# A change to a kernel

A Trainium2 kernel in Tile for eight cores. Each change is traced through the code before it is run; then its result is given, and at the end why.

## The inputs

From the reference program:

~~~python
D_MODEL = 2048
BATCH = 1
SEQ = 256
DEPTH = 1
HEAD_DIM = 128
ROPE_THETA = 10000.0
Q_BLOCK = 128
NEG_INF = -1e30
FOX_HEADS = 6
NSA_HEADS = 4
CMP_LEN = 32
CMP_STRIDE = 16
CMP_HIDDEN = 256
SLC_LEN = 64
SLC_TOPN = 16
WIN = 512
SLC_FORCE = 1e4
DSA_HEADS = 6
DSA_KV_RANK = 256
IDX_HEADS = 16
IDX_DIM = 64
IDX_TOPK_MAX = 256
D_FF = ((8 * D_MODEL + 3 * 256 - 1) // (3 * 256)) * 256
PLE_DIM = 256
ALPHA = (2 * DEPTH) ** 0.25
BETA = (8 * DEPTH) ** -0.25
IN_COLS = sum(w for _, w in SPLITS)
kernel_name = 'hybrid_fox_nsa_dsa_deepnorm'
_drawn_inputs = setup_float32
def setup_float32(seed: int = 0) -> dict:
    key = jax.random.key(0)
    ks = jax.random.split(key, 24)
    L, D = DEPTH, D_MODEL
    cw = CMP_LEN * HEAD_DIM
    def nrm(k, shape, s):
        return jax.random.normal(k, shape, jnp.float32) * s
    return {
        'x': nrm(ks[0], (BATCH, SEQ, D), 1.0),
        'p': nrm(ks[1], (DEPTH, BATCH, SEQ, PLE_DIM), 1.0),
        'w_in': nrm(ks[2], (L, D, IN_COLS), D ** -0.5),
        'fox_f_bias': 3.0 + nrm(ks[3], (L, FOX_HEADS), 0.5),
        'nsa_pe_k': nrm(ks[4], (L, CMP_LEN, HEAD_DIM), 0.1),
        'nsa_pe_v': nrm(ks[5], (L, CMP_LEN, HEAD_DIM), 0.1),
        'nsa_cmp_k1': nrm(ks[6], (L, cw, CMP_HIDDEN), cw ** -0.5),
        'nsa_cmp_k2': nrm(ks[7], (L, CMP_HIDDEN, HEAD_DIM), CMP_HIDDEN ** -0.5),
        'nsa_cmp_v1': nrm(ks[8], (L, cw, CMP_HIDDEN), cw ** -0.5),
        'nsa_cmp_v2': nrm(ks[9], (L, CMP_HIDDEN, HEAD_DIM), CMP_HIDDEN ** -0.5),
        'dsa_kv_norm': 1.0 + nrm(ks[10], (L, DSA_KV_RANK), 0.02),
        'dsa_kv_up': nrm(ks[11], (L, DSA_KV_RANK, 2 * HEAD_DIM), DSA_KV_RANK ** -0.5),
        'w_br_fox': nrm(ks[12], (L, FOX_HEADS * HEAD_DIM, D), (FOX_HEADS * HEAD_DIM) ** -0.5),
        'w_br_nsa': nrm(ks[13], (L, NSA_HEADS * HEAD_DIM, D), (NSA_HEADS * HEAD_DIM) ** -0.5),
        'w_br_dsa': nrm(ks[14], (L, DSA_HEADS * HEAD_DIM, D), (DSA_HEADS * HEAD_DIM) ** -0.5),
        'w_out': nrm(ks[15], (L, D, D), BETA * D ** -0.5),
        'ln1_g': 1.0 + nrm(ks[16], (L, D), 0.02),
        'ln1_b': nrm(ks[17], (L, D), 0.02),
        'w_ffn_in': nrm(ks[18], (L, D, 2 * D_FF), BETA * D ** -0.5),
        'w_ffn_out': nrm(ks[19], (L, D_FF, D), BETA * D_FF ** -0.5),
        'ln2_g': 1.0 + nrm(ks[20], (L, D), 0.02),
        'ln2_b': nrm(ks[21], (L, D), 0.02),
        'w_ple_in': nrm(ks[22], (L, PLE_DIM, D), BETA * PLE_DIM ** -0.5),
        'w_ple_gate': nrm(ks[23], (L, D, D), D ** -0.5),
    }
def setup_float32(seed=0):
    import zlib
    import numpy as np
    out = dict(_drawn_inputs(seed))
    spreads = {}
    factors = {'nsa_pe_k': 8.0,
     'nsa_pe_v': 7.818,
     'nsa_cmp_k1': 3.347,
     'nsa_cmp_k2': 3.238,
     'dsa_kv_norm': 8.0,
     'ln1_g': 8.341,
     'ln1_b': 8.123,
     'ln2_g': 8.657,
     'ln2_b': 8.327,
     'fox_f_bias': 3.867}
    for name, (base, spread) in spreads.items():
        noise = np.random.default_rng([zlib.crc32(name.encode()), seed]).standard_normal(out[name].shape)
        drawn = base * np.exp(spread * noise) if base else spread * noise
        out[name] = jnp.asarray(drawn.astype(out[name].dtype))
    for name, factor in factors.items():
        out[name] = (out[name] * factor).astype(out[name].dtype)
    return out
def setup_inputs():
    return {k: jnp.asarray(v).astype(jnp.bfloat16) for k, v in setup_float32(0).items()}
~~~

## The kernel

This version passes the check below. Parts that the changes do not touch are left out, as marked.

~~~python
import numpy as np
import ml_dtypes
import concourse.bass as bass
from concourse import mybir
BF = mybir.dt.bfloat16
F32 = mybir.dt.float32
I32 = mybir.dt.int32
ALU = mybir.AluOpType
ACT = mybir.ActivationFunctionType
AX = mybir.AxisListType
ALL8 = ("core_a", "core_b", "hbm")
NEG = -1e30
ALPHA = 2.0 ** 0.25
S = 256
D = 2048
FF = 704
# ... lines 17 to 28 left out
def _rope(pos, dim):
# ... lines 30 to 34 left out
    cc = np.concatenate([c, c] * reps, 0)
    ss = np.concatenate([-s, s] * reps, 0)
    return cc.astype(np.float32), ss.astype(np.float32)
def _consts():
    bf = np.zeros((128, 1700), np.float32)
    off = {}
# ... lines 41 to 45 left out
        off[name] = (pos, n)
# ... lines 47 to 121 left out
def kernel(tc, ins, outs):
    nc = tc.nc
    out = outs[0]
    pid = nc.sync.partition_id()
    vpid = nc.vector.partition_id()
    cb, off, ccb, cf, ccf, cg = _consts()
# ... lines 128 to 131 left out
    d_ccf = nc.inline_tensor(ccf, name="c_coref32")
    d_slots = nc.inline_tensor(SLOTS, name="c_slots")
    V, A, T, G, SP = nc.vector, nc.scalar, nc.tensor, nc.gpsimd, nc.sync
    with tc.sbuf_pool(name="sb", bufs=1) as sb, tc.psum_pool(name="ps", bufs=8) as ps:
        def sbt(shape, dt, name, tag=None):
            return sb.tile(shape, dt, name=name, tag=tag or name)
        def pst(shape, dt, name):
            return ps.tile(shape, dt, name=name, tag="b")
        bufE = sbt([128, 4128], BF, "bufE")
        e2 = bufE[:, 0:4096].rearrange("p (r j t) -> p r j t", r=8, j=2)
        xT = sbt([128, 16, 256], BF, "xT")
        iq = sbt([128, 8, 32], F32, "iq")
        hs = sbt([64, 8, 15], BF, "hs")
        v1 = sbt([128, 8, 2, 128], BF, "v1")
        q1 = sbt([128, 8, 2, 32], BF, "q1")
# ... lines 147 to 153 left out
        rs = [bufB[:, 2048 * a:2048 * a + 2048].rearrange("p (r j t) -> p r j t", r=8, j=2) for a in range(2)]
        h2all = [bufA[:, 2048 * a:2048 * a + 2048].rearrange("p (r m t) -> p r m t", r=8, m=2) for a in range(2)]
        oal = [xT[:, 8 * a:8 * a + 8, :] for a in range(2)]
# ... lines 157 to 164 stand in the diff
                chain.append(i)
            return i
        cbt = sbt([128, cb.shape[1]], BF, "cbt")
        cft = sbt([128, cf.shape[1]], F32, "cft")
        cgt = sbt([128, cg.shape[1]], BF, "cgt")
        cfx = sbt([128, 432], F32, "cfx")
        flx = sbt([128, 2, 96], F32, "flx")
        xt = sbt([128, 2, D], BF, "xt", tag="xtok")
        xv = ins["x"][0].rearrange("(t p) d -> p t d", p=128)
        win = ins["w_in"][0].rearrange("(k p) c -> p k c", p=128)
        wik = sbt([128, 16, 80], BF, "wik")
        wiq = sbt([128, 2, 16, 128], BF, "wiq", tag="WC")
        wp2 = sbt([128, 16, 256], BF, "wp2", tag="WB")
        wp1 = sbt([128, 16, 256], BF, "wp1", tag="WA")
        wg = [sbt([128, 16, 256], BF, f"wg{b}") for b in range(3)]
        ccbt = sbt([128, 336], BF, "ccbt")
        ccft = sbt([128, 129], F32, "ccft")
# ... lines 182 to 184 left out
        kvg = sbt([128, 2], BF, "kvg")
        kup = sbt([128, 2, 256], BF, "kup")
        fb = sbt([6, 1], BF, "fb")
# ... lines 188 to 192 left out
        wfi = sbt([128, 16, 2, FF], BF, "wfi")
        ET = mybir.EngineType
        MS = tc.manual_schedule(engines={ET.PE, ET.DVE, ET.Activation, ET.SP, ET.Pool})
        with tc.collective(replica_groups=[list(range(8))], shared_outs=shared, sems=22) as cc, MS:
            sems = list(cc.sems)
            def bcast(sem, dst, src, repeat=None, rearrange=None):
                kw = dict(repeat=repeat) if repeat else dict(rearrange=rearrange)
                return cc.remote_dma_broadcast_einops(dst, src, remote_sem=sem, **kw)
            def C(name, p=128):
                o, n = off[name]
                return cbt[0:p, o:o + n]
# ... lines 204 to 210 left out
            A.dma_start(out=xt[:, :, 1024:1536], in_=xv[:, :, 1024:1536])
            A.dma_start(out=xt[:, :, 1536:2048], in_=xv[:, :, 1536:2048])
            A.dma_start(out=wik[:], in_=win[:, :, 5650:5730])
            A.dma_start(out=cbt[:, 128:], in_=d_cb[:, 128:])
            col = [SP.value_load(d_slots[bass.ds(pid, 1), j:j + 1], min_val=0, max_val=11874 - 256) for j in range(4)]
            for h in range(2):
                load(wiq[:, 0, 8 * h:8 * h + 8], win[:, 8 * h:8 * h + 8, bass.ds(col[0], 128)], 0)
# ... lines 218 to 224 stand in the diff
            load(pe[0:32, :], ins["nsa_pe_k"][0], 0)
            load(pe[32:64, :], ins["nsa_pe_v"][0], 0)
            load(kvg[:], ins["dsa_kv_norm"][0].rearrange("(k p) -> p k", p=128), 0)
            load(kup[:], ins["dsa_kv_up"][0].rearrange("(k p) c -> p k c", p=128), 0)
            load(cgt[:], d_cg[:, :], 0)
            for h in range(2):
                load(wiq[:, 1, 8 * h:8 * h + 8], win[:, 8 * h:8 * h + 8, bass.ds(col[3], 128)])
# ... lines 232 to 239 left out
            load(w2[32:64], ins["nsa_cmp_v2"][0].rearrange("(r p) d -> p r d", p=32), 0)
            load_wg(1)
            load_wg(2)
            for i, n in enumerate(["ln1_g", "ln1_b", "ln2_g", "ln2_b"]):
                load(lnr[16 * i:16 * i + 16, :], ins[n][0].rearrange("(k p) -> k p", p=128), 0)
            load(xo[:], xv[:, :, bass.ds(pid * 256, 256)], 0)
            load(pt[:], ins["p"][0, 0].rearrange("(t p) c -> p t c", p=128), 0)
# ... lines 247 to 302 stand in the diff
            gw = pst([128, 4], F32, "gw")
            for hh in range(4):
                T.matmul(gw[32 * hh:32 * hh + 32, :], ziq[64:80, :], cfx[64:80, 416 + 4 * hh:420 + 4 * hh], start=True, stop=True, tile_position=(64, 32 * hh))
# ... lines 306 to 310 left out
            V.tensor_tensor(ikr[:], ikt[:, 0, :], ikt[:, 1, :], ALU.add)
            gws = sbt([128, 4], F32, "gws")
            V.tensor_copy(gws[:], gw[:])
            zk = sbt([128, 2, 256], BF, "zk")
            i_k = 0
# ... lines 316 to 321 stand in the diff
            iqt = sbt([128, 2, 8, 32], F32, "iqt")
            V.tensor_tensor(iqt[:, 0], iq[:], ccft[:, 64:96].unsqueeze(1).broadcast_to([128, 8, 32]), ALU.mult)
# ... lines 324 to 332 stand in the diff
                lo = 64 * hf
                for u in range(2):
                    T.matmul(ip[:, u, :], iqr[lo:lo + 64, 4 * u:4 * u + 4, :], ikr[lo:lo + 64, :], start=True, stop=True, tile_position=(lo, 0))
# ... lines 336 to 352 stand in the diff
            scw = sbt([32, 256], F32, "scw")
            V.tensor_tensor(scw[:], scp[:], ccbt[0:32, 0:256], ALU.add)
            def topk():
                m8 = sbt([32, 8], F32, "m8")
                for _ in range(8):
                    V.max(m8[:], scw[:])
# ... lines 359 to 361 left out
                V.tensor_scalar(scw[:], scw[:], -2.0e38, NEG, ALU.is_gt, ALU.mult)
                yield
                V.tensor_tensor(drhs[0:32, :], scw[:], ccbt[0:32, 0:256], ALU.add)
                yield
            tk_it = topk()
# ... lines 367 to 398 stand in the diff
                for kt in range(16):
                    T.matmul(zpv[:, t, :], xT[:, kt, t * 128:(t + 1) * 128], wiq[:, 1, kt, :], start=(kt == 0), stop=(kt == 15))
            A.copy(zv[:], zpv[:])
            i_v = bcast(sems[3], v1[:], zv[:], repeat="R p t f -> S p R t f")
            kt1 = scr[:, 0:1024].rearrange("p (c a b) -> p c a b", c=2, a=2)
            kt0 = scr[:, 1024:1536].rearrange("p (a b) -> p a b", a=2)
            tk()
# ... lines 406 to 448 stand in the diff
            T.matmul(qrp[:], C("perm128"), q1r, start=True, stop=True)
            kdr = sbt([128, 256], BF, "kdr")
            tk()
            V.tensor_tensor(kdr[:].rearrange("p (t k) -> p t k", t=2), kt0[:, 0, :].rearrange("p (t k) -> p t k", t=2), rb[:], ALU.mult)
            qt = sbt([128, 2, 10, 32], F32, "qt")
            tk()
# ... lines 455 to 465 left out
            cc.wait_inc(sems[3], i_v, acquire=[v1[:]])
# ... lines 467 to 480 left out
            fa = sbt([6, 2, 256], F32, "fa")
# ... lines 482 to 504 left out
            def strans(pe_, P, n, name, ev):
                tp = pst([128, n, 2, P], BF, name + "tp")
                for i in range(n):
                    for kt in range(2):
                        T.transpose(tp[:, i, kt, :], pe_[:, i, kt * 128:(kt + 1) * 128], C("ident", P)[:, 0:P])
                pT = sbt([128, n, 2, P], BF, name + "pT")
                ev(pT[:], tp[:])
                return pT
            tk()
# ... lines 514 to 523 stand in the diff
                T.matmul(ds_[:, i, :], qr[:, 3 * i:3 * i + 3, :], kdr[:], start=False, stop=True)
            nmD = smax(ds_, 96, 2, "ds")
            pD, smD = sexp(ds_, nmD, 96, 2, "ds")
# ... lines 527 to 544 left out
            A.activation(hx[:, 2], hx[:, 1], ACT.Tanh, scale=0.7978845608028654)
            V.reciprocal(smD[:], smD[:])
            snorm(pD, smD, 2)
            hsnd = sbt([64, 15], BF, "hsnd")
            V.scalar_tensor_tensor(hsnd[:], hx[:, 2], 1.0, hx[:, 0], ALU.add, ALU.mult)
# ... lines 550 to 556 stand in the diff
            oT = sbt([128, 16, 32], BF, "oT")
            od = pst([128, 2, 96], F32, "od")
            for i in range(2):
                for kt in range(2):
                    T.matmul(od[:, i, :], vd[:, kt, :], pTd[:, i, kt, :], start=(kt == 0), stop=(kt == 1))
            A.copy(oT[:, 10:16, :].rearrange("p h q -> p (h q)"), od[:].rearrange("p a b -> p (a b)"))
            i_d = bcast(sems[5], oD, oT[:, 10:16, :], repeat="R p h q -> S p R h q")
# ... lines 564 to 569 left out
            i_f = bcast(sems[6], oF, oT[:, 0:6, :], repeat="R p h q -> S p R h q")
            cc.wait_inc(sems[4], i_h, acquire=[hs[:]])
# ... lines 572 to 582 left out
            T.matmul(kcr[:], C("perm128"), kcs[:], start=True, stop=True)
            kct = sbt([128, 2, 15], F32, "kct")
            V.tensor_tensor(kct[:, 0, :], kcs[:], cgt[:, 512:527], ALU.mult)
            V.tensor_tensor(kct[:, 1, :], kcr[:], cgt[:, 527:542], ALU.mult)
            kcc = sbt([128, 15], BF, "kcc")
            V.tensor_tensor(kcc[:], kct[:, 0, :], kct[:, 1, :], ALU.add)
# ... lines 589 to 594 stand in the diff
            csm = sbt([128, 1], F32, "csm")
            A.activation(cpe[:], csc[:], ACT.Exp, bias=cnm[:], accum_out=csm[:])
            V.reciprocal(csm[:], csm[:])
            V.tensor_scalar(cpe[:], cpe[:], csm[:], gsg[:, 0:1], ALU.mult, ALU.mult)
            ctp = pst([15, 128], BF, "ctp")
            T.transpose(ctp[:], cpe[:], C("ident"))
            cpT = sbt([15, 128], BF, "cpT")
            V.tensor_copy(cpT[:], ctp[:])
            on = pst([128, 128], F32, "on")
            for i in range(2):
# ... lines 605 to 613 stand in the diff
            for n, o, cnt in [("w_br_dsa", 10, 6), ("w_br_fox", 0, 6), ("w_br_nsa", 6, 4)]:
                v = ins[n][0].rearrange("(h p) c -> p h c", p=128)
                for h in range(0, cnt, cnt // 2):
                    load(wbr[:, o + h:o + h + cnt // 2], v[:, h:h + cnt // 2])
            wo = sbt([128, 16, 256], BF, "wo", tag="WA")
            wov = ins["w_out"][0].rearrange("(k p) c -> p k c", p=128)
            for i in range(4):
                load(wo[:, 4 * i:4 * i + 4], wov[:, 4 * i:4 * i + 4])
            wfiv = ins["w_ffn_in"][0].rearrange("(k p) c -> p k c", p=128)
# ... lines 623 to 629 stand in the diff
            wfo = [t[:, i] for t in (wfA, wfB, wfC) for i in range(2)]
            G.memset(wfC[64:128, 1, :], 0.0)
            for k in range(6):
                n = 128 if k < 5 else 64
                for hh in range(2):
                    load(wfo[k][0:n, hh * 1024:hh * 1024 + 1024], ins["w_ffn_out"][0, k * 128:k * 128 + n, hh * 1024:hh * 1024 + 1024])
            wpg = sbt([128, 16, 256], BF, "wpg", tag="wg0")
# ... lines 637 to 643 left out
            lno = sbt([128, 4, 2], F32, "lno")
            V.tensor_copy(lno[:], lnc[:, :, bass.ds(vpid * 2, 2)])
            cc.wait_inc(sems[5], i_d, acquire=[oD])
            cc.wait_inc(sems[6], i_f, acquire=[oF])
            cc.wait_inc(sems[7], i_n, acquire=[oN])
# ... lines 649 to 652 left out
            for a in range(2):
                for b, o_, lo, cnt in ((2, oD, 10, 6), (0, oF, 0, 6), (1, oN, 6, 4)):
# ... lines 655 to 662 left out
                    if b == 1:
                        V.tensor_tensor(mb[:, a], mx[:, a], mt_[:, a], ALU.add)
                        i_m[a] = bcast(sems[8 + a], mall[a], mb[:, a], repeat="R p m t -> S p R m t")
# ... lines 666 to 685 left out
            for a in range(2):
                cc.wait_inc(sems[8 + a], i_m[a], acquire=[mall[a]])
            onesf = sbt([8, 128], F32, "onesf", tag="drhs")
            G.memset(onesf[:], 1.0)
            hb = sbt([128, 2, 2, 128], BF, "hb", tag="zs0")
            def ln_send(h, gi, a, dst, sem, ext, nm, defer=False):
                hsd = sbt([128, 2, 130], BF, f"hsd{a}", tag=("fxp", "nsp")[a])
                n = 130 if ext else 128
                if ext:
                    V.tensor_copy(hsd[:, :, 128], lno[:, gi, :])
                    V.tensor_copy(hsd[:, :, 129], lno[:, gi + 1, :])
                for m in range(2):
                    V.tensor_scalar(hsd[:, m, 0:128], h[:, m, :], lno[:, gi, m:m + 1], None, ALU.mult)
                i1 = bcast(sems[sem], dst, hsd[:, :, 0:n], repeat="R p m t -> S p R m t")
                if defer:
                    return i1, None
                return i1, ln_stat_send(h, a, sem, nm)
            def ln_stat_send(h, a, sem, nm):
                A.copy(hb[:, 0], h)
                A.activation(hb[:, 1], h, ACT.Square)
                sp_ = pst([1, 2, 128], F32, "sp_")
                for m in range(2):
                    T.matmul(sp_[:], C("ones")[:, 0:1], hb[:, :, m, :], start=(m == 0), stop=(m == 1))
                ss = sbt([1, 256], F32, f"ss{a}", tag=("zik", "iqr")[a])
                V.tensor_copy(ss[:], sp_[:].rearrange("p a b -> p (a b)"))
                return bcast(sems[sem + 2], st[nm][:], ss[:], repeat="R p f -> S (R p) f")
            hp1 = sbt([128, 2, 2, 128], F32, "hp1", tag="iqt")
            i_l = []
            for a in range(2):
                op_ = pst([128, 2, 128], F32, "op_")
                for m in range(2):
                    for kt in range(16):
                        T.matmul(op_[:, m, :], wo[:, kt, m * 128:(m + 1) * 128], mall[a][:, kt // 2, kt % 2, :], start=(kt == 0), stop=(kt == 15))
                V.scalar_tensor_tensor(hp1[:, a], op_[:], 0.5, ax[:, a], ALU.mult, ALU.add)
# ... lines 720 to 726 stand in the diff
            ah = sbt([128, 2, 2, 128], F32, "ah", tag="cft")
            ag = sbt([128, 2, 2], F32, "ag")
            V.tensor_scalar(ag[:], lno[:, 0:2, :], ALPHA, None, ALU.mult)
            def ln1_stats(a):
                cc.wait_inc(sems[12 + a], i_l[a][1], acquire=[st[a][:]])
                sp_ = pst([128, 2, 128], F32, "stp")
                T.matmul(sp_[:], onesf[:], st[a][:].rearrange("p (a b) -> p a b", a=2), start=True, stop=True)
                V.tensor_scalar(mu1[:, a], sp_[:, 0, :], 1.0 / D, None, ALU.mult)
                V.tensor_tensor(rs1[:, a], mu1[:, a], mu1[:, a], ALU.mult)
                V.scalar_tensor_tensor(rs1[:, a], sp_[:, 1, :], 1.0 / D, rs1[:, a], ALU.mult, ALU.subtract)
                A.activation(rs1[:, a], rs1[:, a], ACT.Sqrt, bias=eps6[:, 1:2])
                V.reciprocal(rs1[:, a], rs1[:, a])
# ... lines 739 to 744 left out
            def ffn_in(a, i):
                n = 130 if a == 0 else 128
                p = pst([128, 2, 130], F32, "fp")
                if i < 5:
                    for ab in range(2):
                        for kt in range(16):
                            T.matmul(p[:, ab, 0:n], wfi[:, kt, ab, i * 128:(i + 1) * 128], hall[a][:, kt // 2, kt % 2, :], start=(kt == 0), stop=(kt == 15))
                else:
                    for kt in range(16):
                        T.matmul(p[:, 0, 0:n], wft[:, kt], hall[a][:, kt // 2, kt % 2, :], start=(kt == 0), stop=(kt == 15))
                ftmp[a, i] = p
            pend = []
            def ffn_act(a, i):
                p = ftmp.pop((a, i))
                nn = 2 if i < 5 else 1
                if a == 0:
                    V.tensor_copy(cd[:, i, 0:nn], p[:, 0:nn, 128:130])
                    if i == 5:
                        V.tensor_copy(cdx[:], p[64:128, 0, 128:130])
                u = sbt([128, 2, 128], F32, f"u{i % 2}", tag=("ikr", "iqr")[i % 2])
                sa = sbt([128, 128], BF, f"sa{i % 2}")
                mu = mu1[:, a]
                if i < 5:
                    for ab in range(2):
                        V.scalar_tensor_tensor(u[:, ab], mu, cd[:, i, ab, 0:1], p[:, ab, 0:128], ALU.mult, ALU.subtract)
                    V.tensor_tensor(u[:], u[:], rs1[:, a].unsqueeze(1).broadcast_to([128, 2, 128]), ALU.mult)
                    A.activation(sa[:], u[:, 0], ACT.Silu, scale=-1.0, bias=cd[:, i, 0, 1:2])
                else:
                    V.scalar_tensor_tensor(u[:, 0], mu, cd[:, i, 0, 0:1], p[:, 0, 0:128], ALU.mult, ALU.subtract)
                    V.tensor_tensor(u[:, 0], u[:, 0], rs1[:, a], ALU.mult)
                    V.tensor_copy(u[0:64, 1], u[64:128, 0])
                    A.activation(sa[0:64], u[0:64, 0], ACT.Silu, scale=-1.0, bias=cd[0:64, 5, 0, 1:2])
                ffn_flush()
                pend.append((a, i, u, sa))
# ... lines 779 to 785 left out
            def own_h1(a):
                for m in range(2):
                    V.tensor_tensor(ah[:, a, m, :], hp1[:, a, m, :], mu1[:, a], ALU.subtract)
                    V.tensor_tensor(ah[:, a, m, :], ah[:, a, m, :], rs1[:, a], ALU.mult)
                    V.tensor_scalar(ah[:, a, m, :], ah[:, a, m, :], ag[:, 0, m:m + 1], ag[:, 1, m:m + 1], ALU.mult, ALU.add)
            fsd = sbt([128, 2, 16, 128], BF, "fsd", tag="xtok")
            def ffn_out(a):
                for q in range(4):
                    p = pst([128, 4, 128], F32, "fo")
                    for mm in range(4):
                        m = 4 * q + mm
                        for k in range(6):
                            T.matmul(p[:, mm, :], wfo[k][:, m * 128:(m + 1) * 128], act[:, a, k, :], start=(k == 0), stop=(k == 5))
                    (V.tensor_copy if q % 2 == 0 else A.copy)(fsd[:, a, 4 * q:4 * q + 4, :], p[:])
                return bcast(sems[14 + a], rs[a], fsd[:, a].rearrange("p (s j) t -> p s j t", j=2), rearrange="R p S j t -> S p R j t")
# ... lines 801 to 815 stand in the diff
            A.copy(lng[:, :, 32], lnc[:, 3])
            def ple_cd():
# ... lines 818 to 851 stand in the diff
                V.tensor_scalar(res[:, a], prs[a][:].rearrange("p m f -> p (m f)"), c[:, 0:1], c[:, 2:3], ALU.subtract, ALU.mult)
# ... lines 853 to 868 stand in the diff
            ov = out[0].rearrange("(r a i) d -> a r i d", a=2, i=16)
            def emit_out(a, inc):
                cc.wait_inc(sems[20 + a], inc, acquire=[oal[a]])
                SP.dma_start(out=ov[a], in_=oal[a].rearrange("p r c -> p (r c)"))
            i_r = [None, None]
# ... lines 874 to 918 stand in the diff
~~~

## The check

Each version is built for the chip and then run in the instruction-level simulator with its race detector on. The run must end, and the outputs must be finite and agree with the reference within bounds. A version can fail by a data race, a semaphore race, a deadlock, NaN or inf, wrong values, a read of memory that it has not written, or a refusal by the build. The simulator fills memory that was never written with NaN and refuses most reads of bytes that still belong to an earlier tile. Tile gives a tile its slot at its first write; tiles of one tag take their slots in the order in which the code first writes them, while other ready work may be reordered; a deadlock over slots is found when the kernel is built.

## Change 1, to the kernel above

~~~diff
--- before.py
+++ after.py
@@ -157,8 +157,10 @@
         st = [sbt([8, 256], F32, f"st{i}") for i in range(4)]
         shared = [t[:] for t in (bufE, iq, hs, v1, q1, bufA, bufB, xT, *st)]
         chain = []
-        def load(out, in_, depth=3, eng=None):
+        def load(out, in_, depth=3, eng=None, after=None):
             i = (eng or SP).dma_start(out=out, in_=in_)
+            if after is not None:
+                tc.add_manual_dep(i.ins, after.ins.name, mybir.DependencyInfo(mybir.DependencyClass.Sync, mybir.DependencyReason.DATA), reason="load after send")
             if depth:
                 if len(chain) >= depth:
                     tc.add_manual_dep(i.ins, chain[-depth].ins.name, mybir.DependencyInfo(mybir.DependencyClass.Sync, mybir.DependencyReason.DATA), reason="load throttle")
@@ -218,7 +220,57 @@
             for h in range(2):
                 load(wp2[:, 8 * h:8 * h + 8], win[:, 8 * h:8 * h + 8, bass.ds(col[1], 256)], 0)
             load(cft[:], d_cf[:, :], 0)
-            load(ccft[:], d_ccf[bass.ds(pid, 1)].rearrange("o p c -> (o p) c"), 0)
+            zero = sbt([128, 256], BF, "zero")
+            G.memset(zero[:], 0.0)
+            frhs = sbt([128, 256], F32, "frhs")
+            mrhs = sbt([128, 256], BF, "mrhs")
+            drhs = sbt([128, 256], BF, "drhs")
+            one6 = sbt([6, 256], F32, "one6")
+            eps6 = sbt([128, 2], F32, "eps6")
+            G.memset(eps6[:, 0:1], 1e-6)
+            G.memset(eps6[:, 1:2], 1e-5)
+            G.memset(drhs[:], 0.0)
+            G.memset(mrhs[:], 0.0)
+            G.memset(one6[:], 1.0)
+            o_, _ = off["perm64"]
+            G.tensor_copy(cfx[:], cbt[:, o_:o_ + 432])
+            o_, _ = off["foxL0"]
+            G.tensor_copy(flx[:].rearrange("p a b -> p (a b)"), cbt[:, o_:o_ + 192])
+            def warm(n):
+                wup = pst([128, 256], F32, "wup")
+                for _ in range(n):
+                    T.matmul(wup[:], zero[:, 0:128], zero[:], start=True, stop=True)
+            warm(6)
+            for c in range(4):
+                pp = pst([128, 4, 256], BF, "pp")
+                for k in range(4):
+                    for t in range(2):
+                        kt = c * 4 + k
+                        T.transpose(pp[:, k, t * 128:(t + 1) * 128], xt[:, t, kt * 128:(kt + 1) * 128], C("ident"))
+                V.tensor_copy(xT[:, c * 4:c * 4 + 2, :], pp[:, 0:2])
+                A.copy(xT[:, c * 4 + 2:c * 4 + 4, :], pp[:, 2:4])
+                warm(3)
+            def proj(w, m=128):
+                zp = pst([m, 256], F32, "zp")
+                for kt in range(16):
+                    T.matmul(zp[:], w(kt), xT[:, kt, :], start=(kt == 0), stop=(kt == 15))
+                return zp
+            th = sbt([128, 3, 2, 2, 128], BF, "th")
+            def gate(b, m):
+                zp = proj(lambda kt: wg[b][:, kt, m * 128:(m + 1) * 128])
+                for a in range(2):
+                    A.activation(th[:, b, a, m, :].rearrange("p (r i) -> p r i", i=16), zp[:].rearrange("p (r a i) -> p r a i", a=2, i=16)[:, :, a, :], ACT.Tanh, scale=0.5)
+            SC = 128.0 ** -0.5
+            zkp = proj(lambda kt: wik[:, kt, :], 80)
+            zik = sbt([80, 256], F32, "zik")
+            V.tensor_copy(zik[:], zkp[:])
+            ziq = sbt([80, 32], F32, "ziq")
+            V.tensor_copy(ziq[64:80, :], zik[64:80, bass.ds(vpid * 32, 32)])
+            zp = proj(lambda kt: wiq[:, 0, kt, :])
+            zs0 = sbt([128, 8, 32], F32, "zs0")
+            zs0_ev = A.copy(zs0[:].rearrange("p s f -> p (s f)"), zp[:])
+            i_iq = bcast(sems[0], iq[:], zs0[:], rearrange="R p S f -> S p R f")
+            load(ccft[:], d_ccf[bass.ds(pid, 1)].rearrange("o p c -> (o p) c"), 0, after=zs0_ev)
             load(ccbt[:], d_ccb[bass.ds(pid, 1)].rearrange("o p c -> (o p) c"), 0)
             for h in range(4):
                 load(wp1[:, 4 * h:4 * h + 4], win[:, 4 * h:4 * h + 4, bass.ds(col[2], 256)])
@@ -247,56 +299,12 @@
             load(wpi[:], ins["w_ple_in"][0].rearrange("(k p) c -> p k c", p=128), 0)
             for i, n in enumerate(["ln2_g", "ln2_b"]):
                 load(lgb[:, i, :], ins[n][:, bass.ds(pid * 256, 256)].broadcast_to([128, 256]), 0)
-            zero = sbt([128, 256], BF, "zero", tag="zv")
-            G.memset(zero[:], 0.0)
-            frhs = sbt([128, 256], F32, "frhs")
-            mrhs = sbt([128, 256], BF, "mrhs")
-            drhs = sbt([128, 256], BF, "drhs")
-            one6 = sbt([6, 256], F32, "one6")
-            eps6 = sbt([128, 2], F32, "eps6")
-            G.memset(eps6[:, 0:1], 1e-6)
-            G.memset(eps6[:, 1:2], 1e-5)
-            G.memset(drhs[:], 0.0)
-            G.memset(mrhs[:], 0.0)
-            G.memset(one6[:], 1.0)
-            o_, _ = off["perm64"]
-            G.tensor_copy(cfx[:], cbt[:, o_:o_ + 432])
-            o_, _ = off["foxL0"]
-            G.tensor_copy(flx[:].rearrange("p a b -> p (a b)"), cbt[:, o_:o_ + 192])
-            wup = pst([128, 256], F32, "wup")
-            def warm(n):
-                for _ in range(n):
-                    T.matmul(wup[:], zero[:, 0:128], zero[:], start=True, stop=True)
-            warm(9)
-            for c in range(4):
-                pp = pst([128, 4, 256], BF, "pp")
-                for k in range(4):
-                    for t in range(2):
-                        kt = c * 4 + k
-                        T.transpose(pp[:, k, t * 128:(t + 1) * 128], xt[:, t, kt * 128:(kt + 1) * 128], C("ident"))
-                V.tensor_copy(xT[:, c * 4:c * 4 + 2, :], pp[:, 0:2])
-                A.copy(xT[:, c * 4 + 2:c * 4 + 4, :], pp[:, 2:4])
-                warm(4 if c < 3 else 3)
-            def proj(w, m=128):
-                zp = pst([m, 256], F32, "zp")
-                for kt in range(16):
-                    T.matmul(zp[:], w(kt), xT[:, kt, :], start=(kt == 0), stop=(kt == 15))
-                return zp
-            th = sbt([128, 3, 2, 2, 128], BF, "th")
-            def gate(b, m):
-                zp = proj(lambda kt: wg[b][:, kt, m * 128:(m + 1) * 128])
-                for a in range(2):
-                    A.activation(th[:, b, a, m, :].rearrange("p (r i) -> p r i", i=16), zp[:].rearrange("p (r a i) -> p r a i", a=2, i=16)[:, :, a, :], ACT.Tanh, scale=0.5)
-            SC = 128.0 ** -0.5
-            zkp = proj(lambda kt: wik[:, kt, :], 80)
-            zik = sbt([80, 256], F32, "zik")
-            V.tensor_copy(zik[:], zkp[:])
-            ziq = sbt([80, 32], F32, "ziq")
-            V.tensor_copy(ziq[64:80, :], zik[64:80, bass.ds(vpid * 32, 32)])
-            zp = proj(lambda kt: wiq[:, 0, kt, :])
-            zs0 = sbt([128, 8, 32], F32, "zs0")
-            A.copy(zs0[:].rearrange("p s f -> p (s f)"), zp[:])
-            i_iq = bcast(sems[0], iq[:], zs0[:], rearrange="R p S f -> S p R f")
+            fbf = sbt([6, 2], F32, "fbf")
+            kvgf = sbt([128, 2], F32, "kvgf")
+            kupg = sbt([128, 2, 256], BF, "kupg")
+            dgf = sbt([128, 2, 128], F32, "dgf", tag="zik")
+            onesF = sbt([128, 128], F32, "onesF")
+            G.memset(onesF[:], 1.0)
             ikp = pst([128, 2, 256], F32, "ikp")
             T.matmul(ikp[:, 0, :], DUP[0:64], zik[0:64, :], start=True, stop=True)
             T.matmul(ikp[:, 1, :], PDUP[0:64], zik[0:64, :], start=True, stop=True)
@@ -316,6 +324,9 @@
             zp = proj(lambda kt: wp2[:, kt, 0:128])
             A.copy(zk[:, 0], zp[:])
             i_k += bcast(sems[1], e2[:, :, 0, :], zk[:, 0], repeat="R p f -> S p R f")
+            zp = proj(lambda kt: wp2[:, kt, 128:256])
+            A.copy(zk[:, 1], zp[:])
+            i_k += bcast(sems[1], e2[:, :, 1, :], zk[:, 1], repeat="R p f -> S p R f")
             cc.wait_inc(sems[0], i_iq, acquire=[iq[:]])
             iqp = pst([128, 8, 32], F32, "iqp")
             T.matmul(iqp[:], PERM64, iq[:], start=True, stop=True)
@@ -324,9 +335,20 @@
             V.tensor_tensor(iqt[:, 1], iqp[:], ccft[:, 96:128].unsqueeze(1).broadcast_to([128, 8, 32]), ALU.mult)
             iqr = sbt([128, 8, 32], F32, "iqr")
             V.tensor_tensor(iqr[:], iqt[:, 0], iqt[:, 1], ALU.add)
-            zp = proj(lambda kt: wp2[:, kt, 128:256])
-            A.copy(zk[:, 1], zp[:])
-            i_k += bcast(sems[1], e2[:, :, 1, :], zk[:, 1], repeat="R p f -> S p R f")
+            G.tensor_copy(mrhs[0:32, :], ccbt[0:32, 0:256])
+            G.tensor_copy(frhs[0:32, :], ccbt[0:32, 0:256])
+            G.tensor_copy(fbf[:, 0:1], fb[:])
+            G.tensor_scalar(fbf[:, 1:2], fb[:], -1.0, None, ALU.mult)
+            G.tensor_copy(kvgf[:], kvg[:])
+            for k in range(2):
+                G.tensor_scalar(kupg[:, k], kup[:, k], kvgf[:, k:k + 1], None, ALU.mult)
+            zq = sbt([128, 2, 8, 32], BF, "zq")
+            i_q = 0
+            def qproj(j):
+                zp = proj(lambda kt: wp1[:, kt, j * 128:(j + 1) * 128])
+                A.activation(zq[:, j].rearrange("p s f -> p (s f)"), zp[:], ACT.Copy, scale=SC)
+                return bcast(sems[2], q1[:, :, j, :], zq[:, j], rearrange="R p S f -> S p R f")
+            i_q += qproj(0)
             isc = scr[:, 0:1024].rearrange("p (t k) -> p t k", t=4)
             for hf in range(2):
                 ip = pst([128, 2, 256], F32, "ip")
@@ -336,17 +358,16 @@
                 for u in range(2):
                     t = 2 * hf + u
                     V.tensor_scalar(isc[:, t, :], ip[:, u, :], 0.0, gws[:, t:t + 1], ALU.max, ALU.mult)
-            zq = sbt([128, 2, 8, 32], BF, "zq")
-            i_q = 0
-            def qproj(j):
-                zp = proj(lambda kt: wp1[:, kt, j * 128:(j + 1) * 128])
-                A.activation(zq[:, j].rearrange("p s f -> p (s f)"), zp[:], ACT.Copy, scale=SC)
-                return bcast(sems[2], q1[:, :, j, :], zq[:, j], rearrange="R p S f -> S p R f")
-            i_q += qproj(0)
-            pep = pst([128, 64], BF, "pep")
-            T.transpose(pep[:], pe[:], C("ident", 64)[:, 0:64])
-            pes = sbt([128, 2, 32], BF, "pes")
-            A.copy(pes[:].rearrange("p a b -> p (a b)"), pep[:])
+            cc.wait_inc(sems[1], i_k, acquire=[e2])
+            krp2 = pst([128, 2, 256], F32, "krp2")
+            T.matmul(krp2[:], C("perm128"), e2[:, 5:7, 0, :], start=True, stop=True)
+            kdp = pst([128, 256], F32, "kdp")
+            for k in range(2):
+                T.matmul(kdp[:], kupg[:, k, 0:128], e2[:, 4, k, :], start=(k == 0), stop=(k == 1))
+            kds = sbt([128, 256], BF, "kds")
+            A.copy(kds[:], kdp[:])
+            sq = sbt([128, 2, 256], BF, "sq")
+            A.activation(sq[:], e2[:, 4], ACT.Square)
             scp = pst([32, 256], F32, "scp")
             for t in range(4):
                 T.matmul(scp[:], ISEL, isc[:, t, :], start=(t == 0), stop=(t == 3))
@@ -367,32 +388,21 @@
             def tk(n=1):
                 for _ in range(n):
                     next(tk_it, None)
+            krp = pst([128, 256], F32, "krp")
+            T.matmul(krp[:], C("perm128"), kds[:], start=True, stop=True)
             zp1 = proj(lambda kt: wp1[:, kt, 128:256])
-            cc.wait_inc(sems[1], i_k, acquire=[e2])
-            kupg = sbt([128, 2, 256], BF, "kupg")
-            kvgf = sbt([128, 2], F32, "kvgf")
-            A.copy(kvgf[:], kvg[:])
-            for k in range(2):
-                A.activation(kupg[:, k], kup[:, k], ACT.Copy, scale=kvgf[:, k:k + 1])
             A.activation(zq[:, 1].rearrange("p s f -> p (s f)"), zp1[:], ACT.Copy, scale=SC)
             i_q += bcast(sems[2], q1[:, :, 1, :], zq[:, 1], rearrange="R p S f -> S p R f")
-            sq = sbt([128, 2, 256], BF, "sq")
-            A.activation(sq[:], e2[:, 4], ACT.Square)
-            krp2 = pst([128, 2, 256], F32, "krp2")
-            T.matmul(krp2[:], C("perm128"), e2[:, 5:7, 0, :], start=True, stop=True)
-            kdp = pst([128, 256], F32, "kdp")
-            for k in range(2):
-                T.matmul(kdp[:], kupg[:, k, 0:128], e2[:, 4, k, :], start=(k == 0), stop=(k == 1))
-            kds = sbt([128, 256], BF, "kds")
-            A.copy(kds[:], kdp[:])
-            vdp = pst([128, 2, 128], F32, "vdp")
+            pep = pst([128, 64], BF, "pep")
+            T.transpose(pep[:], pe[:], C("ident", 64)[:, 0:64])
+            pes = sbt([128, 2, 32], BF, "pes")
+            A.copy(pes[:].rearrange("p a b -> p (a b)"), pep[:])
             ssp = pst([128, 2], F32, "ssp")
             for t in range(2):
                 for k in range(2):
-                    T.matmul(vdp[:, t, :], e2[:, 4, k, t * 128:(t + 1) * 128], kupg[:, k, 128:256], start=(k == 0), stop=(k == 1))
-            for t in range(2):
-                for k in range(2):
                     T.matmul(ssp[:, t:t + 1], sq[:, k, t * 128:(t + 1) * 128], C("ones")[:, 0:1], start=(k == 0), stop=(k == 1))
+            rr = sbt([128, 2, 2], F32, "rr2")
+            A.activation(rr[:, 0], ssp[:], ACT.Sqrt, bias=eps6[:, 0:1], scale=1.0 / 256.0)
             zv = sbt([128, 2, 128], BF, "zv")
             zpv = pst([128, 2, 128], F32, "zpv")
             for t in range(2):
@@ -406,43 +416,38 @@
             V.tensor_tensor(kt1[:, 0], e2[:, 5:7, 0, :], cgt[:, 0:256].unsqueeze(1).broadcast_to([128, 2, 256]), ALU.mult)
             tk()
             V.tensor_tensor(kt1[:, 1], krp2[:], cgt[:, 256:512].unsqueeze(1).broadcast_to([128, 2, 256]), ALU.mult)
-            krp = pst([128, 256], F32, "krp")
-            T.matmul(krp[:], C("perm128"), kds[:], start=True, stop=True)
-            rr = sbt([128, 2, 2], F32, "rr2")
-            A.activation(rr[:, 0], ssp[:], ACT.Sqrt, bias=eps6[:, 0:1], scale=1.0 / 256.0)
-            tk()
-            V.tensor_tensor(kt0[:, 0, :], kds[:], cgt[:, 0:256], ALU.mult)
+            tk()
+            V.tensor_tensor(kt0[:, 0, :], kdp[:], cgt[:, 0:256], ALU.mult)
+            tk()
+            V.tensor_tensor(kt0[:, 1, :], krp[:], cgt[:, 256:512], ALU.mult)
             tk()
             ksw = sbt([128, 2, 256], BF, "ksw")
             V.tensor_tensor(ksw[:], kt1[:, 0], kt1[:, 1], ALU.add)
             tk()
-            V.tensor_tensor(kt0[:, 1, :], krp[:], cgt[:, 256:512], ALU.mult)
+            V.tensor_tensor(kt0[:, 0, :], kt0[:, 0, :], kt0[:, 1, :], ALU.add)
             tk()
             V.reciprocal(rr[:, 1], rr[:, 0])
             tk()
-            dg = sbt([128, 2, 128], BF, "dg")
             for t in range(2):
-                V.tensor_scalar(dg[:, t], C("ident"), rr[:, 1, t:t + 1], None, ALU.mult)
-            tk()
-            V.tensor_tensor(kt0[:, 0, :], kt0[:, 0, :], kt0[:, 1, :], ALU.add)
+                V.tensor_scalar(dgf[:, t], C("ident"), rr[:, 1, t:t + 1], None, ALU.mult)
+            tk()
+            vdp = pst([128, 2, 128], F32, "vdp")
+            for t in range(2):
+                for k in range(2):
+                    T.matmul(vdp[:, t, :], e2[:, 4, k, t * 128:(t + 1) * 128], kupg[:, k, 128:256], start=(k == 0), stop=(k == 1))
             gate(0, 0)
             vd = sbt([128, 2, 128], BF, "vd")
             for t in range(2):
                 A.activation(vd[:, t], vdp[:, t], ACT.Copy, scale=rr[:, 1, t:t + 1])
             rb = pst([128, 2, 128], F32, "rb")
             for t in range(2):
-                T.matmul(rb[:, t, :], C("ones"), dg[:, t], start=True, stop=True)
+                T.matmul(rb[:, t, :], onesF[:], dgf[:, t], start=True, stop=True)
             vsp = pst([128, 2, 2, 128], BF, "vsp")
             for i in range(2):
                 for kt in range(2):
                     T.transpose(vsp[:, i, kt, :], e2[:, 5 + i, 1, kt * 128:(kt + 1) * 128], C("ident"))
             vsw = sbt([128, 2, 2, 128], BF, "vsw")
             A.copy(vsw[:], vsp[:])
-            A.copy(mrhs[0:32, :], ccbt[0:32, 0:256])
-            A.copy(frhs[0:32, :], ccbt[0:32, 0:256])
-            fbf = sbt([6, 2], F32, "fbf")
-            A.copy(fbf[:, 0:1], fb[:])
-            A.activation(fbf[:, 1:2], fb[:], ACT.Copy, scale=-1.0)
             cc.wait_inc(sems[2], i_q, acquire=[q1[:]])
             qrp = pst([128, 10, 32], F32, "qrp")
             q1r = q1[:, 3:8].rearrange("p r j q -> p (r j) q")
@@ -514,10 +519,10 @@
             nmN = smax(ns_, 128, 2, "ns")
             tk()
             pN, smN = sexp(ns_, nmN, 128, 2, "ns")
+            tk(20)
             V.tensor_tensor(fa[:, 1], fa[:, 1], fa[:, 0], ALU.add)
-            tk()
             V.tensor_tensor_scan(frhs[32:38, :], C("ones", 6)[:, 0:1].broadcast_to([6, 256]), fa[:, 1], 0.0, ALU.mult, ALU.add)
-            tk(9)
+            gate(1, 0)
             ds_ = pst([96, 2, 256], F32, "dsc")
             for i in range(2):
                 T.matmul(ds_[:, i, :], C("rep3"), drhs[:], start=True, stop=False)
@@ -550,7 +555,6 @@
             i_h = bcast(sems[4], hs[:], hsnd[:], repeat="R p f -> S p R f")
             V.reciprocal(smF[:], smF[:])
             snorm(pF, smF, 2)
-            gate(1, 0)
             pTd = strans(pD, 96, 2, "ds", V.tensor_copy)
             pTn = strans(pN, 128, 2, "ns", A.copy)
             pTf = strans(pF, 96, 2, "fx", A.copy)
@@ -589,6 +593,7 @@
             csc = pst([128, 15], F32, "csc")
             T.matmul(csc[:], C("rep4"), ccbt[:, 256:271], start=True, stop=False)
             T.matmul(csc[:], qr[:, 6:10, :], kcc[:], start=False, stop=True)
+            gate(1, 1)
             cnm = sbt([128, 1], F32, "cnm")
             V.tensor_reduce(cnm[:], csc[:], AX.X, ALU.max, negate=True)
             cpe = sbt([128, 15], BF, "cpe")
@@ -605,9 +610,8 @@
                 for kt in range(2):
                     T.matmul(on[:], vsw[:, i, kt, :], pTn[:, i, kt, :], start=(i == 0 and kt == 0), stop=False)
             T.matmul(on[:], vc[:], cpT[:], start=False, stop=True)
-            V.tensor_copy(oT[:, 6:10, :].rearrange("p h q -> p (h q)"), on[:])
+            oN_ev = V.tensor_copy(oT[:, 6:10, :].rearrange("p h q -> p (h q)"), on[:])
             i_n = bcast(sems[7], oN, oT[:, 6:10, :], repeat="R p h q -> S p R h q")
-            gate(1, 1)
             gate(2, 0)
             gate(2, 1)
             wbr = sbt([128, 16, 256], BF, "wbr", tag="WB")
@@ -623,7 +627,7 @@
             for lo, hi, step in ((0, 256, 4), (256, 704, 2)):
                 for ab in range(2):
                     for k in range(0, 16, step):
-                        load(wfi[:, k:k + step, ab, lo:hi], wfiv[:, k:k + step, bass.ds(pid * FF + ab * 5632 + lo, hi - lo)])
+                        load(wfi[:, k:k + step, ab, lo:hi], wfiv[:, k:k + step, bass.ds(pid * FF + ab * 5632 + lo, hi - lo)], after=oN_ev if (lo, ab, k) == (0, 0, 0) else None)
             wfA = sbt([128, 2, D], BF, "wfA", tag="WC")
             wfB = sbt([128, 2, D], BF, "wfB", tag="wg1")
             wfC = sbt([128, 2, D], BF, "wfC", tag="wg2")
@@ -720,7 +724,6 @@
                 i_l.append([ln_send(hp1[:, a], 0, a, hall[a], 10 + a, a == 0, a, True)[0], None])
                 if a == 1:
                     i_l[0][1] = ln_stat_send(hp1[:, 0], 0, 10, 0)
-            i_l[1][1] = ln_stat_send(hp1[:, 1], 1, 10 + 1, 1)
             mu1 = sbt([128, 2, 128], F32, "mu1", tag="cgt")
             tg = sbt([128, 2, 256], F32, "tg", tag="cfx")
             rs1 = sbt([128, 2, 128], F32, "rs1", tag="kupg")
@@ -801,15 +804,26 @@
             hp2 = sbt([128, 2, 2, 128], F32, "hp2", tag="th")
             identf = sbt([128, 128], F32, "identf", tag="frhs")
             A.copy(identf[:], C("ident"))
-            i_2 = [None, None]
-            def ln2(a, defer):
+            agh = sbt([128, 2, 2, 128], F32, "agh", tag="v1")
+            ngh = sbt([128, 2], F32, "ngh")
+            V.tensor_scalar(ngh[:], lno[:, 2, :], -1.0, None, ALU.mult)
+            def pre_h2(a):
+                for m in range(2):
+                    V.tensor_scalar(agh[:, a, m], ah[:, a, m], lno[:, 2, m:m + 1], None, ALU.mult)
+            rsp = [None, None]
+            def ln2(a):
                 cc.wait_inc(sems[14 + a], i_r[a], acquire=[rs[a]])
-                p = pst([128, 2, 128], F32, "rsum")
+                p = rsp[a] = pst([128, 2, 128], F32, "rsum")
                 for r in range(8):
                     T.matmul(p[:], C("ident"), rs[a][:, r], start=(r == 0), stop=(r == 7))
+                hsd = sbt([128, 2, 130], BF, f"hsd{a}", tag=("fxp", "nsp")[a])
+                for m in range(2):
+                    V.scalar_tensor_tensor(hsd[:, m, 0:128], p[:, m], ngh[:, m:m + 1], agh[:, a, m], ALU.mult, ALU.add)
+                i_2[a][0] = bcast(sems[16 + a], h2all[a], hsd[:, :, 0:128], repeat="R p m t -> S p R m t")
                 V.tensor_tensor(hp2[:, a], ah[:, a], p[:], ALU.subtract)
-                i_2[a] = ln_send(hp2[:, a], 2, a, h2all[a], 16 + a, False, 2 + a, defer)
-            cdr = sbt([1, 2, 256], F32, "cdr", tag="qt")
+            i_2 = [[None, None], [None, None]]
+            cdb = sbt([128, 2, 256], F32, "cdb", tag="qt")
+            cdr = [sbt([1, 256], F32, f"cdr{x}", tag=("scw", "one6")[x]) for x in range(2)]
             lng = sbt([128, 16, 33], BF, "lng", tag="sq")
             G.memset(lng[:], 0.0)
             A.copy(lng[:, :, 0], lnc[:, 2])
@@ -818,34 +832,37 @@
                 p = pst([33, 256], F32, "cdp")
                 for kt in range(16):
                     T.matmul(p[:], lng[:, kt, :], wpg[:, kt, :], start=(kt == 0), stop=(kt == 15))
-                V.tensor_copy(cdr[:, 0], p[0:1, :])
-                V.tensor_copy(cdr[:, 1], p[32:33, :])
+                A.copy(cdr[0][:], p[0:1, :])
+                A.copy(cdr[1][:], p[32:33, :])
+            def ple_cd2():
+                p = pst([128, 2, 256], F32, "cdp2")
+                for x in range(2):
+                    T.matmul(p[:, x], onesf[0:1, :], cdr[x][:], start=True, stop=True)
+                A.copy(cdb[:], p[:])
             res = sbt([128, 2, 256], F32, "res", tag="mt_")
-            row = sbt([1, 2, 2, 128], F32, "row", tag="fa")
-            colst = sbt([128, 2, 4], F32, "colst")
+            wrk = sbt([128, 2, 256], F32, "wrk", tag="fa")
+            colst = sbt([128, 2, 6], F32, "colst")
             prs = [None, None]
             def ln2_stats(a):
+                i_2[a][1] = ln_stat_send(hp2[:, a], a, 16 + a, 2 + a)
                 pr = prs[a] = pst([128, 2, 128], F32, "pr")
                 for m in range(2):
                     T.matmul(pr[:, m, :], hp2[:, a, m, :], identf[:], start=True, stop=True)
+            def ln2_stats2(a):
                 cc.wait_inc(sems[18 + a], i_2[a][1], acquire=[st[2 + a][:]])
                 stt = st[2 + a]
                 pc = pst([128, 2], F32, "pc")
                 for x in range(2):
                     T.matmul(pc[:, x:x + 1], stt[:, 128 * x:128 * x + 128], onesf[:, 0:1], start=True, stop=True)
-                prow = pst([1, 256], F32, "prow")
-                T.matmul(prow[:], onesf[:, 0:1], stt[:], start=True, stop=True)
                 c = colst[:, a]
-                rw = row[:, a]
                 V.tensor_scalar(c[:, 0:1], pc[:, 0:1], 1.0 / D, None, ALU.mult)
-                V.tensor_scalar(rw[:, 0], prow[:, 0:128], -1.0 / D, None, ALU.mult)
                 V.tensor_tensor(c[:, 1:2], c[:, 0:1], c[:, 0:1], ALU.mult)
-                V.tensor_tensor(rw[:, 1], rw[:, 0], rw[:, 0], ALU.mult)
                 V.scalar_tensor_tensor(c[:, 1:2], pc[:, 1:2], 1.0 / D, c[:, 1:2], ALU.mult, ALU.subtract)
-                V.scalar_tensor_tensor(rw[:, 1], prow[:, 128:256], 1.0 / D, rw[:, 1], ALU.mult, ALU.subtract)
                 A.activation(c[:, 1:2], c[:, 1:2], ACT.Sqrt, bias=eps6[:, 1:2])
-                A.activation(rw[:, 1], rw[:, 1], ACT.Sqrt, bias=eps6[0:1, 1:2])
+                V.tensor_scalar(c[:, 4:5], c[:, 0:1], -1.0, None, ALU.mult)
+                V.tensor_scalar(wrk[:, a], cdb[:, 0], c[:, 4:5], None, ALU.mult)
                 V.reciprocal(c[:, 2:3], c[:, 1:2])
+                V.scalar_tensor_tensor(wrk[:, a], cdb[:, 1], c[:, 1:2], wrk[:, a], ALU.mult, ALU.add)
                 V.tensor_scalar(c[:, 3:4], c[:, 2:3], 0.5, None, ALU.mult)
             def ln2_res(a):
                 c = colst[:, a]
@@ -853,16 +870,16 @@
                 V.tensor_tensor(res[:, a], res[:, a], lgb[:, 0], ALU.mult)
                 V.tensor_tensor(res[:, a], res[:, a], lgb[:, 1], ALU.add)
                 V.tensor_tensor(res[:, a], res[:, a], ple[:, a], ALU.add)
+            osd = sbt([128, 2, 256], BF, "osd", tag="zk")
+            pgs = [None, None]
+            def ple_mm(a):
                 cc.wait_inc(sems[16 + a], i_2[a][0], acquire=[h2all[a]])
-            osd = sbt([128, 2, 256], BF, "osd", tag="zk")
+                p = pgs[a] = pst([128, 256], F32, "pg")
+                for kt in range(16):
+                    T.matmul(p[:], h2all[a][:, kt // 2, kt % 2, :], wpg[:, kt, :], start=(kt == 0), stop=(kt == 15))
             def ple_out(a):
-                p = pst([128, 256], F32, "pg")
-                for kt in range(16):
-                    T.matmul(p[:], h2all[a][:, kt // 2, kt % 2, :], wpg[:, kt, :], start=(kt == 0), stop=False)
-                rw = row[:, a]
-                T.matmul(p[:], rw[:, 0], cdr[:, 0], start=False, stop=False)
-                T.matmul(p[:], rw[:, 1], cdr[:, 1], start=False, stop=True)
-                A.activation(tg[:, a], p[:], ACT.Tanh, scale=colst[:, a, 3:4])
+                V.tensor_tensor(wrk[:, a], wrk[:, a], pgs[a][:], ALU.add)
+                A.activation(tg[:, a], wrk[:, a], ACT.Tanh, scale=colst[:, a, 3:4])
                 V.tensor_tensor(tg[:, a], tg[:, a], ple[:, a], ALU.mult)
                 V.tensor_tensor(osd[:, a], tg[:, a], res[:, a], ALU.add)
                 return bcast(sems[20 + a], oal[a], osd[:, a], repeat="R p c -> S p R c")
@@ -874,45 +891,58 @@
             for a in range(2):
                 cc.wait_inc(sems[10 + a], i_l[a][0], acquire=[hall[a]])
             ffn_in(0, 0)
+            i_l[1][1] = ln_stat_send(hp1[:, 1], 1, 10 + 1, 1)
+            ffn_in(0, 1)
             ln1_stats(0)
-            ffn_in(0, 1)
             ffn_act(0, 0)
             ffn_in(0, 2)
-            ln1_stats(1)
             ffn_act(0, 1)
             V.tensor_copy(wft[:, :, 0], wfi[:, :, 0, 640:704])
             V.tensor_copy(wft[:, :, 1], wfi[:, :, 1, 640:704])
-            for i in range(2, 6):
-                if i > 2:
-                    ffn_in(0, i)
-                ffn_act(0, i)
+            ffn_in(0, 3)
+            ffn_act(0, 2)
+            ln1_stats(1)
+            ffn_act(0, 3)
+            ffn_in(0, 4)
+            ffn_act(0, 4)
+            ffn_in(0, 5)
+            ffn_act(0, 5)
             ffn_flush()
             ffn_in(1, 0)
+            ffn_in(1, 1)
             i_r[0] = ffn_out(0)
             ffn_act(1, 0)
             own_h1(0)
-            ffn_in(1, 1)
             ffn_act(1, 1)
+            pre_h2(0)
             ffn_in(1, 2)
             ffn_act(1, 2)
-            ln2(0, True)
             ffn_in(1, 3)
+            ln2(0)
             ffn_act(1, 3)
-            i_2[0] = (i_2[0][0], ln_stat_send(hp2[:, 0], 0, 16, 2))
             ffn_in(1, 4)
+            ln2_stats(0)
             ffn_act(1, 4)
-            ln2_stats(0)
+            ple_cd()
+            own_h1(1)
             ffn_in(1, 5)
             ffn_act(1, 5)
+            ple_cd2()
+            ln2_stats2(0)
             ffn_flush()
+            ple_mm(0)
+            i_r[1] = ffn_out(1)
+            pre_h2(1)
             ln2_res(0)
-            own_h1(1)
-            ple_cd()
             i_o0 = ple_out(0)
-            i_r[1] = ffn_out(1)
             emit_out(0, i_o0)
-            ln2(1, False)
+            warm(8)
+            ln2(1)
+            warm(4)
             ln2_stats(1)
+            warm(6)
+            ln2_stats2(1)
+            ple_mm(1)
             ln2_res(1)
             i_o1 = ple_out(1)
             emit_out(1, i_o1)
~~~

### Trace

1. The diff, hunk by hunk.
 - `load` gains `after`, a Sync dependency.
 - The setup, warm-up, `xT`, `zik` and `zs0` code moves ahead of the `ccft` load. `zero` leaves tag `zv`. `warm` takes a fresh PSUM tile per call. The `ccft` load gets `after=zs0_ev`.
 - `fbf`, `kvgf`, `kupg`, `dgf` (tag `zik`) and `onesF` are declared, and Pool writes most of them.
 - The second `wp2` projection and the `sems[1]` wait move earlier; `krp2`, `kdp`, `krp`, `pep`, `ssp`, `vdp` are reordered, and `kt0` reads `kdp`.
 - `tk(20)` replaces `tk(9)`; `gate(1,0)` and `gate(1,1)` move; the first `wfi` load waits on `oN_ev`.
 - The LN2 tail gains `agh` (tag `v1`), `ngh`, `cdb` (tag `qt`), `cdr` (tags `scw`, `one6`), `wrk` (tag `fa`) and `pgs`; the stat sends and the final order change.

2. Can the `after` waits block SP for ever? `zs0_ev` is `A.copy(zs0...)`. It needs `wiq[:, 0]`, `xT` and, through them, `xt`, `cbt`. All those loads precede `ccft` in the code or sit on the ACT queue, so SP stalls only on work it has already fed. `oN_ev` reads `on`, fed by `vsw`, `pTn`, `vc` and `cpT`; the printed loads behind those, such as `pe`, `w2`, `cgt` and `ccbt`, all come before the `wfi` loop. No cycle arises.

3. Do the Pool moves meet engine rules? `G.tensor_copy(mrhs[0:32, :], ccbt...)`, `frhs`, `fbf`, `kvgf` and the `kupg` products have only SBUF operands. The Trainium skill's PSUM page forbids Pool any PSUM operand, and none occurs here. `fb`, `kvg`, `kup` and `ccbt` are DMA targets from loads ahead of these lines (`fb`'s own load is in left-out lines). `mrhs` gets its memset before rows 0 to 31 are overwritten, on the same queue and cores, with Tile tracking both writes.

4. Does `dgf` in the slot of `zik` overwrite live data? `zik` is 80 by 256 fp32, 1024 bytes; `dgf` is 2 by 128 fp32, 1024 bytes. The printed readers of `zik` are the `ziq` copy and the two `ikp` matmuls, all before `dgf` is first written. Its reader, `T.matmul(rb[:, t, :], onesF[:], dgf[:, t]...)`, precedes `ss0`, the next holder. Both operands are fp32, and `onesF` is set by `G.memset(onesF[:], 1.0)`. The product repeats `rr` down every partition, as `dg` with bf16 ones did.

5. Is `cc.wait_inc(sems[1], i_k, acquire=[e2])` safe in its earlier place? Both sends, `e2[:, :, 0, :]` and `e2[:, :, 1, :]`, are now issued before it and before the `sems[0]` wait. So each core sends both halves before it waits for peers. The count `i_k` sums both sends.

6. Can the eight PSUM slots run out? From `krp2`: krp2, kdp, scp, krp, zp1, pep, ssp, zpv make eight; `vdp` is the ninth. By the line of `vdp`, `scp` has been read for `scw`, `zp1` for `zq`, `pep` for `pes`, `ssp` for `rr`, `zpv` for `zv`, `krp2` for `kt1`, and `kdp` and `krp` for `kt0`. Every reader stands earlier in the code, so `vdp` waits on nothing behind itself. `wup` tiles have no reader. In the tail, `pr` and `pg` for `a=0` stay live through `ffn_out(1)`, which adds four `fo` tiles: six. At `ffn_in(1,5)` the live ones are its own tile and `pr`. `gate(1,0)` adds one tile, freed by its Tanh; around it some score lines are left out.

7. Does the top-k generator finish before `drhs` is read? `drhs[0:32]` is written in its final step. The generator has eight rounds and two final yields; lines 359 to 361 hide the yields per round. With two per round there are 18 resumptions, so `tk(20)` alone completes it. It stands before `ds_`, with many earlier `tk` calls as well.

8. Stat sends: `i_l[1][1]` is set after `ffn_in(0, 0)`, and `ln1_stats(1)` comes later, after `ffn_act(0, 2)`. The call with `sem=11` uses `sems[13]`, which `ln1_stats(1)` waits on. `ss1` (tag `iqr`) is written before `u1` of (0,1), so tag order is consistent. Trips: (0,0) sets `u0`, (0,3) sets `u1`, (1,5) sets `u1`; each flush comes one act later, before that parity is rewritten. `ss1` for `ln2_stats(1)` follows the final flush.

9. Is every FFN tile produced before its use? `ffn_in` and `ffn_act` pairs cover i = 0 to 5 for both halves. `wft` is copied before `ffn_in(0, 5)`. `ffn_out(0)` follows the flush of (0,5). `ln1_stats(0)` precedes `ffn_act(0, 0)`, and `ln1_stats(1)` precedes `ffn_act(1, 0)`.

10. Is the LN2 arithmetic unchanged? `hsd = p * (-g) + g * ah` equals `g * (ah - p)`, as `hp2` times gamma did. Formerly PSUM added `-mean*c + std*d` to `pg`. Now `wrk = cdb0 * (-mean)`, then `+ cdb1 * std`, then `+ pgs`, and Tanh is scaled by `colst[:, a, 3:4]`, half of 1/std. `c[:, 1:2]` holds the Sqrt result when it multiplies `cdb[:, 1]`. `ple_cd2` precedes `ln2_stats2(0)`. Each VectorE instruction here has one PSUM input, which the Trainium skill's PSUM page allows.

11. `cdp2` is 2 by 256 fp32, exactly one 2 KiB bank. Its two `start` matmuls write disjoint columns and never accumulate. Although the second clears the first's bits, the skill's PSUM page says only bits are cleared, so the first's data survives.

12. Tag sizes: `cdr` 1024 bytes against `scw` and `one6` at 1024; `cdb` 2048 against `qt` 2560; `wrk` 2048 against `fa` 2048. Last uses of the older names lie in the attention phase or before it. New own space is about 1 KiB (`zero`, `onesF`), less 512 for `dg`.

13. Can `agh` in the slot of `v1` collide with a remote write? `v1` is in `shared`, and peers write it only by the `sems[3]` broadcast. `cc.wait_inc(sems[3], i_v, acquire=[v1[:]])` takes the full count in attention, and `agh` is first written in `pre_h2(0)`, after the FFN began. It takes 2048 of 4096 bytes. The printed lines show no later access through the name `v1`; whether the collective holds a shared tile to its exit is not printed.

14. Do peers overwrite `rs` or `h2all` too soon? A peer's `ln2(0)` send follows its `sems[14]` wait, which needs this core's `ffn_out(0)`. `h2all[1]` needs `ffn_out(1)`. `oal` lands in `xT` long after the last gate projection. Each exchange keeps its acquire: `ple_mm` waits on `sems[16 + a]` before reading.

15. No step reached a failure. The riskiest new access is `agh` in `v1`'s slot, closed by the `sems[3]` wait and the tag order. The residue is the builder's handling of that shared tile and the hidden PSUM lines. The forecast is a pass.

Verdict before the run: it passes the check (chance of passing: 77 in 100).

### Result

The version passed the check.

## Why change 1 passed

A near version deadlocked:

~~~text
concourse.bass_interp.DeadlockException: Deadlock detected!
Tile zv_508 (needed by I-542, InstTensorCopy from kernel.py::411) is waiting for a slot of tag 'zv' (without tag= or offset=, a tile's tag is its name) of pool 'sb' (bufs=1); all of that tag's slots are held by zero_196.
If the tiles on a line above must be live at the same time, raise bufs= for their tag or give some of them another tag.
Core 0, ins I-543, InstRemoteDMABroadcastHostgenTriggerAnt from kernel.py::202 deadlocked waiting for instruction I-542, InstTensorCopy from kernel.py::411 to complete in instruction I-543
[cut]
~~~

From that version to this one:

~~~diff
--- before.py
+++ after.py
@@ -221,5 +221,5 @@
                 load(wp2[:, 8 * h:8 * h + 8], win[:, 8 * h:8 * h + 8, bass.ds(col[1], 256)], 0)
             load(cft[:], d_cf[:, :], 0)
-            zero = sbt([128, 256], BF, "zero", tag="zv")
+            zero = sbt([128, 256], BF, "zero")
             G.memset(zero[:], 0.0)
             frhs = sbt([128, 256], F32, "frhs")
@@ -237,6 +237,6 @@
             o_, _ = off["foxL0"]
             G.tensor_copy(flx[:].rearrange("p a b -> p (a b)"), cbt[:, o_:o_ + 192])
-            wup = pst([128, 256], F32, "wup")
             def warm(n):
+                wup = pst([128, 256], F32, "wup")
                 for _ in range(n):
                     T.matmul(wup[:], zero[:, 0:128], zero[:], start=True, stop=True)
@@ -928,6 +928,6 @@
             ffn_in(1, 5)
             ffn_act(1, 5)
+            ple_cd2()
             ln2_stats2(0)
-            ple_cd2()
             ffn_flush()
             ple_mm(0)
~~~

Rule, from the message and the Tile slot rule: a tag with `bufs=1` gives its slot to a new tile only after the last access of the old one. The easiest break was `zero`. It is read by every `warm` matmul, `T.matmul(wup[:], zero[:, 0:128], zero[:]...)`, and change 1 adds `warm(8)`, `warm(4)` and `warm(6)` in the tail. `zero` therefore now lives into the tail of the kernel, up to `warm(6)`.

The near version still had `zero = sbt([128, 256], BF, "zero", tag="zv")`. Its message says `zv_508` waits for a slot of tag `zv` "held by zero_196". The copy I-542 is `A.copy(zv[:], zpv[:])`, and I-543 is the broadcast that sends `zv` into `v1`. `zero` would be released only by the tail `warm` calls, which follow attention and FFN matmuls fed by ACT instructions placed after that stuck copy, such as `A.copy(oT[:, 10:16, :]...)`. So the copy waits for work that stands behind it.

The passing version drops `tag="zv"`. The tile takes the tag `zero`, which no other printed tile uses, and `zv` finds its slot free. The other two differences, the `wup` tile taken per call and `ple_cd2()` moved ahead of `ln2_stats2(0)`, do not touch tag `zv`. The kernel before the change shared the tag safely because its printed `warm` calls all ended in the `xT` loop, before `zv` was written.

On a chip. No chip run of this version is shown, and a pass in the simulator leaves that open.

The trace in hindsight. The forecast was right, but no step decided the real point. Step 1 recorded that `zero` "leaves tag `zv`" and step 12 counted its space; none traced that the tail `warm` calls extend its life past the first write of `zv`. Step 6 treated the `wup` tiles only as PSUM slots.

Step 10 is false in "Each VectorE instruction here has one PSUM input": `V.tensor_scalar(wrk[:, a], cdb[:, 0], ...)` has none; the fact is at most one. Step 8 is false in "each flush comes one act later" for (1,5): no `ffn_act` follows it, and the explicit `ffn_flush()` after `ln2_stats2(0)` flushes it. The other numbers recount correctly.

Step 2 rested partly on left-out loads of `xt` and `cbt`, and step 7 on hidden yields. The pass settles, in the simulator, the step 13 doubt about `agh` in the slot of `v1`.

To carry over. When a change adds a late use of a tile that shares a `bufs=1` tag, check whether the next tile of that tag is first written before that use, and whether the late use depends on it.
